# A change to a kernel

A Trainium2 kernel in raw Bass. Each change is traced through the code before it is run; then its result is given, and at the end why.

## The inputs

From the reference program:

~~~python
D_MODEL = 1024
BATCH = 1
SEQ = 256
DEPTH = 2
DEC_BATCH = 8
DEC_SEQ = 1
PAST_LEN = 1024
PAGE_SIZE = 128
N_AB = (DEPTH + 1) // 2
N_C = DEPTH // 2
H_A = 8
DH_A = 64
MOBA_BLOCK = 256
MOBA_TOPK = 3
MOBA_Q_BLOCK = 16
H_B = 8
DK_B = 64
DV_B = 64
RET_CHUNK = 128
H_C = 8
DH_C = D_MODEL // H_C
MLSTM_CHUNK = 128
D_FF = 11 * D_MODEL // 4
CONV_W = 3
ROPE_THETA = 10000.0
EPS = 1e-6
W_A = H_A * DH_A
W_B = H_B * DV_B
W_C = H_C * DH_C
IN_AB = 3 * W_A + 2 * H_B * DK_B + 2 * W_B
IN_C = 4 * W_C + 2 * H_C
AB_SPLITS = (W_A, 2 * W_A, 3 * W_A, 3 * W_A + H_B * DK_B, 3 * W_A + 2 * H_B * DK_B, 3 * W_A + 2 * H_B * DK_B + W_B)
C_SPLITS = (W_C, 2 * W_C, 3 * W_C, 4 * W_C, 4 * W_C + H_C)
F32 = jnp.float32
kernel_name = "moba_retnet_mlstm_convffn_step"
~~~

The reference program's inputs, by name, type and shape:

~~~text
x_prompt: float32 [1, 256, 1024]
x_sample: float32 [8, 1, 1024]
cache_k: float32 [1, 80, 128, 8, 64]
cache_v: float32 [1, 80, 128, 8, 64]
page_table: int32 [8, 8]
state_ret: float32 [1, 8, 8, 64, 64]
state_mlstm_C: float32 [1, 8, 8, 128, 128]
state_mlstm_n: float32 [1, 8, 8, 128]
state_mlstm_m: float32 [1, 8, 8]
state_ffn_conv: float32 [2, 8, 2, 2816]
ab_norm_g: float32 [1, 1024]
ab_w_in: float32 [1, 1024, 3584]
ab_ret_norm_g: float32 [1, 512]
ab_w_out: float32 [1, 1024, 1024]
c_norm_g: float32 [1, 1024]
c_w_in: float32 [1, 1024, 4112]
c_gate_bias: float32 [1, 2, 8]
c_out_norm_g: float32 [1, 1024]
c_w_out: float32 [1, 1024, 1024]
ffn_norm_g: float32 [2, 1024]
ffn_w1: float32 [2, 1024, 2816]
ffn_w3: float32 [2, 1024, 2816]
ffn_conv_w: float32 [2, 3, 2816]
ffn_conv_b: float32 [2, 2816]
ffn_w2: float32 [2, 2816, 1024]
final_norm_g: float32 [1024]
~~~

## The kernel

This version passes the check below. Parts that the changes do not touch are left out, as marked.

~~~python
from contextlib import ExitStack
import concourse.bass as bass
import numpy as np
from concourse import mybir
F32 = mybir.dt.float32
F32R = mybir.dt.float32r
I32 = mybir.dt.int32
ALU = mybir.AluOpType
ACT = mybir.ActivationFunctionType
AX = mybir.AxisListType.X
P = 128
D = 1024
KT = D // P
TP = 256
NB = 8
T = TP + NB
# ... lines 17 to 19 left out
H = 8
DA = 64
# ... lines 22 to 26 left out
EPS = 1e-6
# ... lines 28 to 31 left out
RING = 4
# ... lines 33 to 35 left out
C_ID, C_PERM, C_BONES = 0, 128, 256
C_COS, C_SIN = 384, 384 + T
C_AMASK = C_SIN + T
C_RDIFF = C_AMASK + 384
C_MMASK = C_RDIFF + 384
C_RDEC = C_MMASK + 384
C_GAM = C_RDEC + 16
C_QSEL = C_GAM + 4
# ... lines 44 to 59 stand in the diff
ROPED = list(range(0, 8)) + list(range(12, 20))
JOBS1 = [(n, t, half) for n, t in (("q", 2), ("k", 2), ("v", 2), ("k", 0), ("k", 1), ("v", 0), ("v", 1)) for half in (0, 1)]
CRING = 3
EXP_MAX = 41.0
def jobs_until(u):
    return sum(len(v) for k, v in JOBS_AFTER.items() if k <= u)
# ... lines 66 to 92 left out
def build(nc, consts, x_prompt, x_sample, cache_k, cache_v, page_table, state_ret, state_mlstm_C, state_mlstm_n,
# ... lines 94 to 97 left out
    with ExitStack() as ctx:
        sems = {}
        def sem(name):
            if name not in sems:
                sems[name] = ctx.enter_context(nc.semaphore(name))
            return sems[name]
# ... lines 104 to 111 left out
        raw = [sbuf(ctx, f"w_raw{i}", [P, 8, 256]) for i in range(RING)]
        with ExitStack() as st:
            w_pairs = [sbuf(st, f"v_far{i}", [P, 2, 512]) for i in range(2 * RING)]
        whi = [sbuf(ctx, f"w_hi{i}", [P, 8, P], F32R) for i in range(RING)]
        wlo = [sbuf(ctx, f"w_lo{i}", [P, 8, P], F32R) for i in range(RING)]
# ... lines 117 to 123 left out
        actA = [sbuf(ctx, "actA_hi", [P, KT, T], F32R), sbuf(ctx, "actA_lo", [P, KT, T], F32R)]
        cst = sbuf(ctx, "cst", [P, NCONST])
# ... lines 126 to 131 left out
        rstd = sbuf(ctx, "rstd", [P, T])
        var = sbuf(ctx, "var", [P, T])
        nwt = sbuf(ctx, "nwt", [P, T])
        bank = [ctx.enter_context(nc.psum_tensor(f"bank{i}", [P, 512], F32)) for i in range(8)]
        with ExitStack() as st:
            z0 = sbuf(st, "z0", [P, 28, T])
            tok = {n: sbuf(st, f"tok_{n}", [P, 2, 512]) for n in ("ka", "va", "kb", "vb")}
            tks = {n: sbuf(st, f"tks_{n}", [NB, 512]) for n in ("qa", "ka", "va", "kb", "vb")}
            kv = [sbuf(st, f"kv{i}", [P, 2, 512]) for i in range(4)]
            with ExitStack() as su:
                head_pairs = [sbuf(su, f"v_head{i}", [P, 2, 512]) for i in range(2)]
            smx = [sbuf(st, f"smx{i}", [P, 384]) for i in range(2)]
# ... lines 144 to 148 left out
            s0 = sbuf(st, "s0", [P, 4, NB, DA])
            sm = sbuf(st, "sm", [P, 80])
            pts = sbuf(st, "pts", [P, NPAGE, 64])
            rst = sbuf(st, "rst", [64, 512])
            dgs = sbuf(st, "dgs", [NB, NB, H])
            dgp = sbuf(st, "dgp", [NB, NB, H])
            pg = sbuf(st, "pg", [1, NB * NPAGE], I32)
        zf = z0[:, :, :].rearrange("p a b -> p (a b)")
        kdec = zf[:, 4 * T:4 * T + 1024].rearrange("p (t n) -> p t n", t=2)
        ovv = tok["kb"]
        prd = rst[0:NB, :]
        sqf = sq[:, :, :].rearrange("p a b -> p (a b)")
        prow = [zf[0:32, 8 * T:8 * T + PAST], sqf[0:32, 0:PAST]]
        vdg = [sqf[0:NB, 1024 + 512 * i:1536 + 512 * i].rearrange("p (b e) -> p b e", b=NB) for i in range(2)]
# ... lines 163 to 189 left out
        def as_pair(two_pages):
            return two_pages.rearrange("p (t n) -> p t n", t=2)
# ... lines 192 to 199 stand in the diff
            return 4 + (4 * b + n) % 3
        y_rows = [raw[i][:, 0:4, :].rearrange("p a b -> p (a b)") for i in range(3)]
        x_tok = zf[:, 0:2048].rearrange("p (t n) -> p t n", t=2)
# ... lines 203 to 207 left out
        perm = cst[:, C_PERM:C_PERM + P]
        bones = cst[:, C_BONES:C_BONES + P]
        cos = cst[:, C_COS:C_COS + T]
        sin = cst[:, C_SIN:C_SIN + T]
        eye8 = cst[0:NB, C_ID:C_ID + NB]
        def zt(n, c, a=0, b=T):
            return z0[:, TILE0[n] + c, a:b]
        U_IN0, U_OUT0, U_UP0, U_DN0, U_IN1, U_OUT1, U_UP1, U_DN1, U_END = np.cumsum(
            [0, 28, 8, 44, 32, 34, 8, 44, 32]).tolist()
        E_IN0, E_OUT0, E_UP0, E_DN0, E_IN1, E_OUT1, E_UP1, E_DN1, E_END = np.cumsum(
# ... lines 218 to 224 stand in the diff
            if U_OUT1 <= u < U_OUT1 + 8:
                return u // 2 + (2 if u < U_OUT1 + 4 else -2)
# ... lines 227 to 235 left out
        w_out0 = ab_w_out[0].rearrange("(k p) n -> p k n", p=P)
# ... lines 237 to 243 left out
        def _(sp):
            def load_raw(r, src, i8=0):
                if r >= RING:
                    sp.wait_ge(sem("lo_ready"), 2 * (r - RING) + 2 + i8)
                sp.dma_start(raw[r % RING][:, 0:src.shape[1], :], src).then_inc(sem(f"w_landed{r % RING}"), 16)
            pages = [None]
            def k_pages(j):
# ... lines 251 to 255 left out
                    sp.wait_ge(sem("k_reduced"), j - KRING + 1)
# ... lines 257 to 261 left out
            def v_pair(n, s, *freed):
# ... lines 263 to 277 left out
            loaded = 0
# ... lines 279 to 281 left out
            sp.dma_start(cst[:, C_PERM:NCONST], consts[:, C_PERM:NCONST]).then_inc(sem("const_landed"), 16)
            for n in range(1, 14):
                load_raw(n, w_in0[:, :, 256 * n:256 * n + 256])
                if n == 4:
                    sp.wait_ge(sem("pages_landed"), 16)
# ... lines 287 to 325 stand in the diff
            for b in range(NB):
                sp.dma_start(ret_sample[0, b].rearrange("(c q) d e -> (q d) c e", q=2), s0[:, :, b, :]).then_inc(sem("s0_landed"), 16)
# ... lines 328 to 342 left out
            sp.wait_ge(sem("lo_ready"), U_IN1 - 2 * RING + 2)
# ... lines 344 to 369 left out
            sp.wait_ge(sem("lo_ready"), U_OUT1 + 8)
# ... lines 371 to 383 left out
        def _(pool):
# ... lines 385 to 406 left out
            def split_lo(u):
                pool.wait_ge(sem("hi_ready"), u + 1)
                if u == LOOK:
                    pool.wait_ge(sem("lo_ready"), LOOK)
                G.tensor_tensor(wlo[u % RING][:], raw[u // 2 % RING][:, :, first_col(u):first_col(u) + P],
                                whi[u % RING][:].bitcast(F32), ALU.subtract).then_inc(sem("lo_ready"), 1)
            def rope_cos(u):
                r = ROPED.index(u)
                pool.wait_ge(sem("evac"), u + 1)
# ... lines 416 to 422 left out
                pool.wait_ge(sem("sin_prod"), r + 1)
                pool.wait_ge(sem("cos_prod"), r + 1)
                G.tensor_tensor(z0[:, u, :], smx[r % 2][:, 0:T], rmk[r % 2][:, 0:T], ALU.add).then_inc(sem("roped"), 1)
            for u in range(28):
                if u + LOOK < 28:
                    split_lo(u + LOOK)
                if u == 2:
                    pool.wait_ge(sem("ss_done"), 1)
                    G.memset(q2[:].bitcast(F32), 0.0).then_inc(sem("pool_set"), 1)
                if u - 1 in ROPED:
# ... lines 433 to 444 stand in the diff
                                tks["vb"][:, DA * h:DA * h + DA].unsqueeze(1).to_broadcast([NB, NB, DA]),
                                ALU.mult).then_inc(sem("v_diag"), 1)
            pool.wait_ge(sem("gate_act"), 1)
# ... lines 448 to 453 stand in the diff
                for s in range(4):
                    G.memset(ffa[s][:, 0:2], 0.0).then_inc(sem("pool_set"), 1)
# ... lines 456 to 475 left out
            pool.wait_ge(sem("lo_ready"), U_IN1 + 30)
# ... lines 477 to 479 left out
            pool.wait_ge(sem("jobs_out"), len(JOBS) + 6)
# ... lines 481 to 501 left out
            pool.wait_ge(sem("gate_act"), 2)
# ... lines 503 to 506 left out
                    pool.wait_ge(sem("gate_act"), a - 27)
                G.tensor_tensor(z1[:, a:b, :], z1[:, a:b, :], z1[:, a - 8:b - 8, :], ALU.mult).then_inc(sem("mix_gated"), 1)
            for h in range(1, H, 2):
                pool.wait_ge(sem("mix_hi"), H // 2 + h + 2)
                pool.wait_ge(sem("mix_lo"), 5 + h)
                G.tensor_tensor(actA[1][:, h, :], z1[:, 8 + h, :], actA[0][:, h, :].bitcast(F32), ALU.subtract).then_inc(sem("mix_lo"), 1)
            ffn_pool(1, 3)
        @block.scalar
        def _(act):
# ... lines 516 to 531 left out
                    act.wait_ge(sem("mm_done"), u - RING + 1 + i8)
                nk = row_tiles(u)[1]
                A(whi[u % RING][:, 0:nk, :], raw[pair_of(u) % RING][:, 0:nk, first_col(u):first_col(u) + P], ACT.Copy
                  ).then_inc(sem("hi_ready"), 1)
# ... lines 536 to 541 left out
            def rsqrt_seed(name, n, src, tmp, dst):
                act.preload_act_table_set("natural_log_exp_and_others")
                act.wait_ge(sem(f"{name}_var"), n)
                A(tmp, src, ACT.Ln).then_inc(sem("ln_done"), 1)
                lns[0] += 1
                act.wait_ge(sem("ln_done"), lns[0])
                A(dst, tmp, ACT.Exp, scale=-0.5).then_inc(sem(f"{name}_seed"), 1)
# ... lines 549 to 580 left out
                    A(dst, bank[5 + n % 2][0:dst.shape[0], :], ACT.Copy, scale=scale).then_inc(sem("jobs_out"), 1)
            def samp_rows(g, t):
                act.wait_ge(sem("samp_st"), 2 * g + t + 1)
                A(prow[g][:, 512 * t:512 * t + 512], bank[4][0:32, :], ACT.Copy).then_inc(sem("samp_rows"), 1)
            def samp_exp(g):
                act.wait_ge(sem("samp_bias"), g + 1)
                for n in range(NBLK):
                    blk = prow[g][:, MOBA_BLOCK * n:MOBA_BLOCK * n + MOBA_BLOCK]
                    A(blk, blk, ACT.Exp, bias=sm[0:32, 24 + n:25 + n],
                      accum_out=sm[0:32, 32 + n:33 + n]).then_inc(sem("samp_exp"), 1)
                A(sm[0:32, 36:37], sm[0:32, 68:69], ACT.Exp, bias=sm[0:32, 28:29]).then_inc(sem("samp_exp"), 1)
            def samp_pt_out(g):
                act.wait_ge(sem("samp_pt"), g + 1)
                A(pts[:, :, 32 * g:32 * g + 32], bank[4][:, 256:512].rearrange("p (a b) -> p a b", a=NPAGE), ACT.Copy
                  ).then_inc(sem("samp_pt_out"), 1)
            def evac(u):
                act.wait_ge(sem("mm_done"), u + 1)
                A(z0[:, u, :], bank[in0_bank(u)][:, 0:T], ACT.Copy, scale=DA ** -0.5 if u < 4 or 16 <= u < 20 else 1.0
                  ).then_inc(sem("evac"), 1)
            for u in range(U_LATE):
# ... lines 601 to 604 left out
                if u == 0:
# ... lines 606 to 611 left out
                    for l in range(2):
                        act.wait_ge(sem("param_t"), 4 + l)
                        A(convb[l][:].rearrange("p b j f -> p (b j f)"), bank[5 + l][:, 0:352], ACT.Copy).then_inc(sem("param_out"), 1)
                    A(pick3[:], cst[0:64, C_HMASK:C_HMASK + 8], ACT.Copy).then_inc(sem("param_out"), 1)
# ... lines 616 to 623 stand in the diff
                act.dma_start(os_[0].rearrange("b o h d -> (b o) (h d)"), tks[n][:]).then_inc(sem("stored"), 16)
            n_stored += 4
# ... lines 626 to 639 left out
                    act.wait_ge(sem("attn_pv"), h - 1)
                A(ptt[h % 2][:], bank[6][:, 0:384], ACT.Copy).then_inc(sem("attn_pt_out"), 1)
            def attn_out(c):
                act.wait_ge(sem("attn_pv"), 2 * c + 2)
                A(actA[0][:, c, 0:TP], bank[0][:, 0:TP], ACT.Copy).then_inc(sem("attn_hi"), 1)
            def ret_mask(h):
                if h >= 2:
                    act.wait_ge(sem("ret_pv"), h - 1)
                A(rmk[h % 2][:], cst[:, C_RDIFF:C_RDIFF + 384], ACT.Exp, scale=LOG_G[h]).then_inc(sem("ret_mask"), 1)
# ... lines 649 to 716 stand in the diff
                    if n < 7:
                        split_hi(u0 + n + LOOK + 1)
# ... lines 719 to 759 left out
                        act.dma_start(o.rearrange("t (f p) -> t f p", p=P), rows).then_inc(sem("stored"), 16)
# ... lines 761 to 779 left out
            act.wait_ge(sem("stored"), 16 * n_stored)
            act.wait_ge(sem("s0_landed"), 32 * NB)
# ... lines 782 to 807 left out
            act.dma_start(m_prompt[0, 0].rearrange("(h o) -> h o", o=1), g8[:, 2:3]).then_inc(sem("stored"), 16)
# ... lines 809 to 814 left out
                A(dst, bank[4 + n % 4][0:dst.shape[0], :], ACT.Copy).then_inc(sem("jobs_out"), 1)
# ... lines 816 to 823 left out
                    act.wait_ge(sem("jobs_out"), len(JOBS) + 2)
                    A(q3[0:NB, :], ts1["q"][:], ACT.Copy).then_inc(sem("rows_hi"), 1)
                if j == 4:
                    act.wait_ge(sem("jobs_out"), len(JOBS) + 4)
# ... lines 828 to 837 left out
            act.dma_start(m_sample[0], s8[:, 11, :]).then_inc(sem("stored"), 16)
# ... lines 839 to 842 left out
                    act.wait_ge(sem("rows_lo"), 4)
# ... lines 844 to 850 left out
                A(z1[:, h, 0:TP], b[:, 0:TP], ACT.Square).then_inc(sem("head_sq"), 1)
# ... lines 852 to 866 left out
                        A(z1[:, 24:30, :], z1[:, 24:30, :], ACT.Sigmoid).then_inc(sem("gate_act"), 1)
# ... lines 868 to 874 left out
            A(z1[:, 0:8, TP:T], z1[:, 16:24, TP:T], ACT.Square).then_inc(sem("head_sq"), 1)
# ... lines 876 to 878 left out
                A(z1[:, c, :], z1[:, c, :], ACT.Sigmoid).then_inc(sem("gate_act"), 1)
            act.wait_ge(sem("head_out"), 3 * H)
            act.wait_ge(sem("mm_done"), U_OUT1)
            for h in range(H):
                act.wait_ge(sem("ret_mix"), H // 2 + h + 1)
                A(actA[0][:, h, :], z1[:, 8 + h, :], ACT.Copy).then_inc(sem("mix_hi"), 1)
                if h == 2:
                    act.dma_start(C_prompt[0, 0].rearrange("h e d -> e h d"), tk1["k"][:, 0, :].rearrange("p (h d) -> p h d", h=H)
                                  ).then_inc(sem("stored"), 16)
# ... lines 888 to 895 left out
                    act.dma_start(n_prompt[0, 0], R_A[:, 0:DC]).then_inc(sem("stored"), 16)
# ... lines 897 to 899 left out
            act.wait_ge(sem("stored"), 16 * n_stored)
# ... lines 901 to 911 left out
            act.wait_ge(sem("stored"), 16 * n_stored)
            act.wait_ge(sem("row_stored"), 32)
        @block.vector
        def _(dve):
# ... lines 916 to 921 left out
            def split_lo(u, i8=0):
                if u >= U_END:
                    return
                dve.wait_ge(sem("hi_ready"), u + 1 + i8)
                nk = row_tiles(u)[1]
                V.tensor_tensor(wlo[u % RING][:, 0:nk, :], raw[pair_of(u) % RING][:, 0:nk, first_col(u):first_col(u) + P],
                                whi[u % RING][:, 0:nk, :].bitcast(F32), ALU.subtract).then_inc(sem("lo_ready"), 1)
# ... lines 929 to 955 left out
            for rot in (cos, sin):
                step(V.tensor_tensor(rot, rot, rstd[:], ALU.mult))
            def rope_sin(u):
                r = ROPED.index(u)
# ... lines 960 to 966 stand in the diff
                    dve.wait_ge(sem("q_b"), b + 1)
                    dve.wait_ge(sem(f"kv_landed{j % KRING}"), 32 * (j // KRING + 1))
                    V.tensor_tensor(kv[j % KRING][:], kv[j % KRING][:], bank[QUERY_BANK[b]][:, :].unsqueeze(1).to_broadcast([P, 2, 512]),
# ... lines 970 to 973 left out
                                    kv[(j - 1) % KRING][:].rearrange("p t (h d) -> p t h d", h=H), AX, ALU.add).then_inc(sem("k_reduced"), 1)
            def own_scores():
                dve.wait_ge(sem("jobs_out"), JOBS.index(("t", "ka", 2)) + 1)
                step(V.tensor_tensor(prd, tks["qa"][:], tks["ka"][:], ALU.mult))
# ... lines 978 to 980 left out
            def samp_choose(g):
                dve.wait_ge(sem("samp_rows"), 2 * g + 2)
# ... lines 983 to 1002 left out
            def samp_norm(g):
                dve.wait_ge(sem("samp_exp"), 5 * g + 5)
                step(V.tensor_reduce(sm[0:32, 37:38], sm[0:32, 32:37], AX, ALU.add))
                step(V.reciprocal(sm[0:32, 38:39], sm[0:32, 37:38]))
                V.tensor_scalar(sm[0:32, 39:40], sm[0:32, 36:37], sm[0:32, 38:39], None, ALU.mult).then_inc(sem("samp_p"), 1)
                V.tensor_scalar(prow[g], prow[g], sm[0:32, 38:39], None, ALU.mult).then_inc(sem("samp_p"), 1)
            def own_weights(g):
                dve.wait_ge(sem("own_s"), g + 2)
                V.tensor_tensor(dgp[:, 4 * g:4 * g + 4, :], bank[4][0:NB, 0:32].rearrange("p (b h) -> p b h", b=4),
                                eye8[:, 4 * g:4 * g + 4].unsqueeze(2).to_broadcast([NB, 4, H]), ALU.mult).then_inc(sem("own_diag"), 1)
            for u in range(U_LATE):
                if u - 1 in ROPED:
                    rope_sin(u - 1)
# ... lines 1016 to 1033 stand in the diff
                V.tensor_reduce(sm[:, 5 + 2 * s:6 + 2 * s], smx[s][:, 128:384], AX, ALU.max, negate=True).then_inc(sem("attn_nmax"), 1)
            def attn_norm(h):
# ... lines 1036 to 1040 left out
            def attn_lo(c):
                dve.wait_ge(sem("attn_hi"), c + 1)
                V.tensor_tensor(actA[1][:, c, 0:TP], bank[0][:, 0:TP], actA[0][:, c, 0:TP].bitcast(F32),
                                ALU.subtract).then_inc(sem("attn_lo"), 1)
            def ret_weights(h):
# ... lines 1046 to 1093 stand in the diff
            for c in range(4):
                V.scalar_tensor_tensor(z0[:, c, :], z0[:, 24 + c, :], gains[:, G_RET + c:G_RET + c + 1], z0[:, 20 + c, :],
                                       ALU.mult, ALU.mult).then_inc(sem("ret_mix"), 1)
            for c in range(4):
# ... lines 1098 to 1113 stand in the diff
                                ALU.add).then_inc(sem("x_ready"), 1)
            def out_proj(stage, u0, e0, g, dst):
                for n in range(8):
                    split_lo(u0 + n + LOOK)
                    dve.wait_ge(sem("mm_done"), u0 + n + 1)
# ... lines 1119 to 1132 left out
                    dve.wait_ge(sem("mm_done"), u + 1 + i8)
# ... lines 1134 to 1177 left out
                            dve.wait_ge(sem("mm_done"), u_dn + 8 * c + j + 1)
# ... lines 1179 to 1190 left out
                dve.wait_ge(sem("mm_done"), U_IN1 + t + 1)
# ... lines 1192 to 1199 left out
                V.tensor_tensor(dst, ts1[name][:], src.bitcast(F32), ALU.subtract).then_inc(sem("rows_lo"), 1)
            def in1(e, c, scale, i8=0):
                dve.wait_ge(sem("mm_done"), U_IN1 + e + 1 + i8)
# ... lines 1203 to 1311 left out
                dve.wait_ge(sem("mix_hi"), H // 2 + h + 2)
                if h:
                    dve.wait_ge(sem("mix_lo"), 5 + h)
                V.tensor_tensor(actA[1][:, h, :], z1[:, 8 + h, :], actA[0][:, h, :].bitcast(F32), ALU.subtract).then_inc(sem("mix_lo"), 1)
# ... lines 1316 to 1345 left out
        def _(pe):
# ... lines 1347 to 1349 left out
            def claim(b, name, value):
                if b in last_reader:
                    pe.wait_ge(*last_reader[b])
                last_reader[b] = (sem(name), value)
# ... lines 1354 to 1396 left out
            def query(b):
                claim(QUERY_BANK[b], "k_mult", 4 * b + 4)
                if b == 0:
                    pe.wait_ge(sem("rows_lo"), 1)
                    pe.wait_ge(sem("param_out"), 7)
                M(bank[QUERY_BANK[b]][:, :], pick3[:, b:b + 1].to_broadcast([64, P]), q2[:], start=True, stop=True).then_inc(sem("q_b"), 1)
            def samp_st(g, t):
                pe.wait_ge(sem("k_reduced"), 16 * g + 16)
                claim(4, "samp_rows", 2 * g + t + 1)
                for q in range(4):
                    ins = TR(bank[4][0:32, P * q:P * q + P],
                             sc_all[:, 4 * t + q, 4 * g:4 * g + 4, :].rearrange("p b h -> p (b h)"), ident)
                ins.then_inc(sem("samp_st"), 1)
            def own_column():
                claim(4, "own_diag", 2)
                pe.wait_ge(sem("own_diag"), 1)
                for g in range(2):
# ... lines 1414 to 1433 stand in the diff
            def v_round(n):
                g, i = n // 4, n % 4
                pe.wait_ge(sem("samp_pt_out"), g + 1)
                pe.wait_ge(sem(f"v_landed{n}"), 128)
                for t in range(2):
                    for s in range(4):
                        b, page = 4 * g + s, 2 * i + t
                        ins = M(v_out(g, s), pts[:, page, 8 * b:8 * b + 8], v_home[n][s][:, t, :], start=False, stop=page == NPAGE - 1)
                        if t:
                            ins.then_inc(sem("v_used"), 1)
            def in0_unit(u):
                claim(in0_bank(u), "evac", u + 1)
                unit(u, in0_bank(u), actA, ready=("norm_lo", 0) if u == 0 else None)
            for u in range(U_LATE):
                in0_unit(u)
                if u == 0:
# ... lines 1450 to 1458 left out
                    for l in range(2):
                        claim(5 + l, "param_out", 5 + l)
                        for q in range(4):
                            ins = TR(bank[5 + l][:, 88 * q:88 * q + 88], cb_rows[l][:, q, :], ident[0:88, 0:88])
# ... lines 1463 to 1471 stand in the diff
                    for t in range(2):
                        M(bank[6][:, t:t + 1], rstd[0:1, P * t:P * t + P], ones[0:1, 0:1], start=True, stop=True)
                    M(bank[6][0:NB, 2:3], rstd[0:1, TP:T], ones[0:1, 0:1], start=True, stop=True).then_inc(sem("param_t"), 1)
                for n in range(jobs_until(u - 1), jobs_until(u)):
# ... lines 1476 to 1489 stand in the diff
                for t in range(3):
                    ins = TR(bank[6][:, P * t:P * t + P], smx[h % 2][:, P * t:P * t + P], ident)
# ... lines 1492 to 1496 left out
            def attn_pv(h):
                c, r = h // 2, 64 * (h % 2)
                if h % 2 == 0:
                    claim(0, "attn_lo", c + 1)
                pe.wait_ge(sem("attn_pt_out"), h + 1)
                v = tok["va"]
                causal_pv(bank[0][r:r + 64, :], v[:, 0, DA * h:DA * h + DA], v[:, 1, DA * h:DA * h + DA], ptt[h % 2]
                          ).then_inc(sem("attn_pv"), 1)
# ... lines 1505 to 1510 left out
            def ret_pv(h):
# ... lines 1512 to 1514 left out
                pe.wait_ge(sem("ret_masked"), h + 1)
                v = tok["vb"]
# ... lines 1517 to 1608 stand in the diff
                for n in range(8):
                    b = (e0 + n) % RING
# ... lines 1611 to 1839 left out
~~~

## The check

Each version is built for the chip and then run in the instruction-level simulator with its race detector on. The run must end, and the outputs must be finite and agree with the reference within bounds. A version can fail by a data race, a semaphore race, a deadlock, NaN or inf, wrong values, a read of memory that it has not written, or a refusal by the build. The simulator fills memory that was never written with NaN and refuses most reads of bytes that still belong to an earlier tile.

## Change 1, to the kernel above

~~~diff
--- before.py
+++ after.py
@@ -44,16 +44,18 @@
 C_HMASK = C_QSEL + 4
 NCONST = C_HMASK + 8
 G_AB, G_RET, G_C, G_OUT, G_FFN, G_FIN = 0, 8, 12, 20, 28, 44
-JOBS_AFTER = {5: [("t", "qa", 2)], 10: [("t", "ka", 0), ("t", "ka", 1), ("t", "ka", 2)],
-              13: [("t", "va", 0), ("t", "va", 1), ("t", "va", 2)], 21: [("t", "kb", 0), ("t", "kb", 1), ("t", "kb", 2)],
-              24: [("t", "vb", 0), ("t", "vb", 1), ("t", "vb", 2)]}
+JOBS_AFTER = {5: [("t", "qa", 2)], 10: [("t", "ka", 0), ("t", "ka", 1)], 11: [("t", "ka", 2)],
+              13: [("t", "va", 0), ("t", "va", 1)], 14: [("t", "va", 2)], 21: [("t", "kb", 0), ("t", "kb", 1)],
+              22: [("t", "kb", 2)], 24: [("t", "vb", 0), ("t", "vb", 1)], 25: [("t", "vb", 2)]}
 JOBS = [j for u in sorted(JOBS_AFTER) for j in JOBS_AFTER[u]]
-QUERY_AFTER = {6: 0, 9: 1, 12: 2, 16: 3, 20: 4, 21: 5}
-QUERY_BANK = (3, 7, 3, 7, 3, 7, 4, 7)
+QUERY_AFTER = {6 + 2 * b: b for b in range(8)}
+QUERY_BANK = (3, 7) * 4
+ROPE_BANK = (4, 2)
+SQ_BANK = (2, 5, 1, 6)
 KRING = 6
 KPAIRS = 32
-K_FROM = [0] * 8 + [1, 2, 3, 5, 6, 7, 9, 10, 11, 12, 13, 14, 15, 16, 19, 21, 22]
-K_LOADED = {4: 6, 10: 7, 11: 9, 12: 12, 13: 15}
+K_FROM = [0] * 8 + [2, 4, 6, 8, 10, 12, 14, 15, 17, 19, 20, 22, 24, 26, 28, 30, 33]
+K_LOADED = {6: 6, 9: 8, 10: 12, 11: 16, 12: 19, 13: 23}
 U_LATE = 24
 MIX_BANK = (4, 6, 7, 0, 1, 5, 4, 6)
 TILE0 = {"qa": 0, "ka": 4, "va": 8, "qb": 12, "kb": 16, "vb": 20, "gb": 24}
@@ -192,8 +194,8 @@
         raw_pairs = [as_pair(raw[r][:, 4 * i:4 * i + 4, :].rearrange("p a b -> p (a b)")) for r in (2, 3, 0, 1) for i in range(2)]
         act_pairs = [as_pair(a[:, 4 * T:4 * T + 1024]) for a in far]
         misc_pairs = act_pairs + [tok["ka"], as_pair(zf[:, 20 * T:20 * T + 1024])]
-        v_home = [raw_pairs[0:4], raw_pairs[4:8], w_pairs[0:4], w_pairs[4:8], kv[0:4], misc_pairs,
-                  head_pairs + [tok["va"], as_pair(zf[:, 16 * T:16 * T + 1024])], kv[0:4]]
+        v_home = [raw_pairs[0:4], raw_pairs[4:8], kv[0:4], w_pairs[0:4], w_pairs[4:8], misc_pairs, kv[0:4],
+                  head_pairs + [tok["va"], as_pair(zf[:, 16 * T:16 * T + 1024])]]
         ww = [cst[:, C_AMASK:C_AMASK + 384], cst[:, C_RDIFF:C_RDIFF + 384]]
         R_I, R_F, R_D, R_T, R_B, R_A, R_M, R_E = (sq[0:H, n, :] for n in range(8))
         def seq_bank(b, n):
@@ -218,7 +220,7 @@
             [0, 28, 8, 44, 8, 34, 8, 44, 8]).tolist()
         y_bank = {(0, 0): 4, (0, 1): (E_DN1 + 4) % RING, (1, 0): 5, (1, 1): 6, (2, 0): (E_DN1 + 5) % RING, (2, 1): (E_DN1 + 6) % RING}
         def in0_bank(u):
-            return u % 3 if u < U_LATE else (u - U_LATE) % 2
+            return u % 2
         def first_col(u):
             return H if u == U_IN1 + 1 else P * (u % 2)
         def pair_of(u):
@@ -287,39 +289,37 @@
                 for j in range(loaded, K_LOADED.get(n, loaded)):
                     k_pages(j)
                 loaded = K_LOADED.get(n, loaded)
-            for r, upto in enumerate((20, 23, 26, 29)):
+            for r, upto in enumerate((27, 30, 32, 32)):
                 for j in range(loaded, upto):
                     k_pages(j)
                 loaded = upto
                 for s in range(2 * (r % 2), 2 * (r % 2) + 2):
                     v_pair(r // 2, s, ("lo_ready", 22 + 2 * r))
-            for j in range(loaded, KPAIRS):
-                k_pages(j)
-            for s in range(4):
-                v_pair(2, s, ("mm_done", 25 + s))
-            for s in range(4):
-                v_pair(3, s)
-            for s in range(4):
-                v_pair(4, s, ("k_reduced", 31 + s if s < 2 else 25 + s))
-            v_pair(5, 0)
-            v_pair(5, 1)
-            v_pair(5, 2, ("stored", 64))
-            v_pair(5, 3)
-            def out0_raw(n, used):
-                sp.wait_ge(sem("v_used"), used)
-                load_raw(U_OUT0 // 2 + n, w_out0[:, :, 256 * n:256 * n + 256])
             sp.wait_ge(sem("k_reduced"), KPAIRS)
             for b in range(NB):
                 sp.dma_start(s0[:, :, b, :], state_ret[0, b].rearrange("(c q) d e -> (q d) c e", q=2)
                              ).then_inc(sem("s0_landed"), 16)
+            for s in range(4):
+                v_pair(2, s)
+            for s in range(4):
+                v_pair(3, s, ("mm_done", 25 + s))
+            for s in range(4):
+                v_pair(4, s)
+            v_pair(5, 0)
+            v_pair(5, 1)
+            v_pair(5, 2, ("stored", 64))
+            v_pair(5, 3, ("jobs_out", len(JOBS)))
+            def out0_raw(n, used):
+                sp.wait_ge(sem("v_used"), used)
+                load_raw(U_OUT0 // 2 + n, w_out0[:, :, 256 * n:256 * n + 256])
             out0_raw(0, 2)
-            v_pair(6, 0, ("attn_pv", H), ("ret_pv", H))
-            v_pair(6, 1)
-            v_pair(6, 2)
-            v_pair(6, 3)
             for s in range(4):
-                v_pair(7, s, ("v_used", 17 + s))
+                v_pair(6, s, ("v_used", 9 + s))
             out0_raw(1, 4)
+            v_pair(7, 0, ("attn_pv", H), ("ret_pv", H))
+            v_pair(7, 1)
+            v_pair(7, 2)
+            v_pair(7, 3)
             out0_raw(2, 6)
             out0_raw(3, 8)
             sp.wait_ge(sem("s_new"), 4)
@@ -433,12 +433,13 @@
                     rope_add(u - 1)
                 if u in ROPED:
                     rope_cos(u)
-            pool.wait_ge(sem("evac"), 28)
-            G.tensor_tensor(z0[:, 24:28, :], z0[:, 24:28, :], rstd[:].unsqueeze(1).to_broadcast([P, 4, T]), ALU.mult
-                            ).then_inc(sem("mix_gated"), 1)
             pool.wait_ge(sem("jobs_out"), len(JOBS))
             pool.wait_ge(sem("q_b"), NB)
             for h in range(H):
+                if h == 2:
+                    pool.wait_ge(sem("evac"), 28)
+                    G.tensor_tensor(z0[:, 24:28, :], z0[:, 24:28, :], rstd[:].unsqueeze(1).to_broadcast([P, 4, T]), ALU.mult
+                                    ).then_inc(sem("mix_gated"), 1)
                 if h >= 2:
                     pool.wait_ge(sem("kv_outer"), h - 1)
                 G.tensor_tensor(vdg[h % 2], eye8.unsqueeze(2).to_broadcast([NB, NB, DA]),
@@ -448,6 +449,11 @@
             pool.wait_ge(sem("ob_prompt"), 4)
             pool.wait_ge(sem("ob_sample"), 2)
             G.tensor_tensor(z0[:, 24:28, :], z0[:, 24:28, :], z0[:, 8:12, :], ALU.mult).then_inc(sem("mix_gated"), 1)
+            pool.wait_ge(sem("v_used"), 20)
+            for n in range(2):
+                pool.wait_ge(sem("hi_ready"), U_OUT0 + n + 1)
+                G.tensor_tensor(wlo[(U_OUT0 + n) % RING][:], raw[(U_OUT0 + n) // 2 % RING][:, :, P * n:P * n + P],
+                                whi[(U_OUT0 + n) % RING][:].bitcast(F32), ALU.subtract).then_inc(sem("lo_ready"), 1)
             def ffn_pool(l, stage):
                 add_squares(stage)
                 pool.wait_ge(sem("x_ready"), 8 * (stage + 1))
@@ -616,8 +622,8 @@
                 if u == 4:
                     act.wait_ge(sem("param_t"), 6)
                     A(rcol[:, 0:3], bank[6][:, 0:3], ACT.Copy).then_inc(sem("param_out"), 1)
-                if u == 23:
-                    samp_rows(0, 0)
+                if u in (20, 21):
+                    samp_rows(0, u - 20)
             act.wait_ge(sem("jobs_out"), len(JOBS) - 3)
             for n, op, os_ in (("ka", k_prompt, k_sample), ("va", v_prompt, v_sample)):
                 act.dma_start(op[0, 0].rearrange("(t p) h d -> p t (h d)", p=P), tok[n][:]).then_inc(sem("stored"), 16)
@@ -649,68 +655,67 @@
             def ob_out(c):
                 act.wait_ge(sem("ret_pv"), 2 * c + 2)
                 A(z0[:, 8 + c, 0:TP], bank[1][:, 0:TP], ACT.Copy).then_inc(sem("ob_prompt"), 1)
-            samp_rows(0, 1)
+            samp_exp(0)
             act.wait_ge(sem("roped"), 16)
             for h in range(H):
                 attn_exp(h)
                 if h == 0:
                     evac(24)
                     evict_jobs(jobs_until(23), jobs_until(24))
+                    samp_rows(1, 0)
                 if h >= 1:
                     attn_scale(h - 1)
                 if h >= 2:
                     attn_pt(h - 2)
                 if h == 1:
-                    samp_exp(0)
                     evac(25)
+                    evict_jobs(jobs_until(24), jobs_until(25))
+                    samp_pt_out(0)
                 if h == 2:
+                    samp_rows(1, 1)
                     evac(26)
                 if h >= 1:
                     ret_mask(h - 1)
                 if h == 2:
                     evac(27)
-                if h == 4:
-                    samp_pt_out(0)
+                if h == 3:
+                    samp_exp(1)
                 if h >= 3 and h % 2:
                     attn_out((h - 3) // 2)
                 if h >= 4 and h % 2 == 0:
                     ob_out((h - 4) // 2)
                 if h == 6:
-                    samp_rows(1, 0)
-                if h == 7:
-                    samp_rows(1, 1)
+                    samp_pt_out(1)
             attn_scale(H - 1)
             attn_pt(H - 2)
             ret_mask(H - 1)
+            act.wait_ge(sem("mix_gated"), 1)
+            A(z0[:, 24:28, :], z0[:, 24:28, :], ACT.Silu).then_inc(sem("gate_act"), 1)
             ob_out(2)
             attn_pt(H - 1)
-            samp_exp(1)
-            attn_out(3)
             ob_out(3)
-            act.wait_ge(sem("ret_state"), 1)
-            A(rst[:], bank[3][0:64, :], ACT.Copy).then_inc(sem("ob_prompt"), 1)
-            samp_pt_out(1)
-            act.wait_ge(sem("ob_prompt"), 5)
-            act.wait_ge(sem("stored"), 16 * n_stored)
-            act.dma_start(ret_prompt[0, 0].rearrange("h d e -> d h e"), rst[:].rearrange("p (h e) -> p h e", h=H)
-                          ).then_inc(sem("stored"), 16)
-            n_stored += 1
-            act.wait_ge(sem("mix_gated"), 1)
-            A(z0[:, 24:28, :], z0[:, 24:28, :], ACT.Silu).then_inc(sem("gate_act"), 1)
             act.wait_ge(sem("ob_sample"), 2)
             A(z0[:, 0:4, :], z0[:, 8:12, :], ACT.Square).then_inc(sem("head_sq"), 1)
-            rsqrt_seed("ret", 4, z0[:, 4:8, :], z0[:, 12:16, :], z0[:, 20:24, :])
+            attn_out(3)
             act.wait_ge(sem("v_used"), 16)
             for n in range(2):
+                split_hi(U_OUT0 + n)
+            rsqrt_seed("ret", 4, z0[:, 4:8, :], z0[:, 12:16, :], z0[:, 20:24, :])
+            for n in (2, 3):
                 split_hi(U_OUT0 + n)
             act.wait_ge(sem("v_used"), 24)
             for c in range(4):
                 act.wait_ge(sem("ret_mix"), c + 1)
                 A(actA[0][:, 4 + c, :], z0[:, c, :], ACT.Copy).then_inc(sem("mix_hi"), 1)
             act.wait_ge(sem("samp_o"), 1)
-            A(actA[0][:, 0:4, TP:T], bank[5][:, 0:32].rearrange("p (c b) -> p c b", c=4), ACT.Copy).then_inc(sem("mix_hi"), 1)
-            for n in (2, 3):
-                split_hi(U_OUT0 + n)
+            A(actA[0][:, 0:4, TP:T], bank[4][:, 0:32].rearrange("p (c b) -> p c b", c=4), ACT.Copy).then_inc(sem("mix_hi"), 1)
+            act.wait_ge(sem("ret_state"), 1)
+            A(rst[:], bank[0][0:64, :], ACT.Copy).then_inc(sem("ob_prompt"), 1)
+            act.wait_ge(sem("ob_prompt"), 5)
+            act.wait_ge(sem("stored"), 16 * n_stored)
+            act.dma_start(ret_prompt[0, 0].rearrange("h d e -> d h e"), rst[:].rearrange("p (h e) -> p h e", h=H)
+                          ).then_inc(sem("stored"), 16)
+            n_stored += 1
             act.wait_ge(sem("stored"), 16 * n_stored)
             def out_inputs(stage, u0, g):
                 for n in range(8):
@@ -960,7 +965,7 @@
                 dve.wait_ge(sem("swapped"), r + 1)
                 if r >= 2:
                     dve.wait_ge(sem("roped"), r - 1)
-                V.tensor_tensor(smx[r % 2][:, 0:T], bank[4][:, 0:T], sin, ALU.mult).then_inc(sem("sin_prod"), 1)
+                V.tensor_tensor(smx[r % 2][:, 0:T], bank[ROPE_BANK[r % 2]][:, 0:T], sin, ALU.mult).then_inc(sem("sin_prod"), 1)
             def k_step(j):
                 if j < KPAIRS:
                     b = j // 4
@@ -1016,18 +1021,21 @@
                 if u == 6:
                     dve.wait_ge(sem("rows_hi"), 1)
                     dve.wait_ge(sem("jobs_out"), 1)
-                    V.tensor_tensor(q2[32:32 + NB, :], tks["qa"][:], q2[0:NB, :].bitcast(F32), ALU.subtract).then_inc(sem("rows_lo"), 1)
+                    V.tensor_tensor(q2[32:32 + NB, :], bank[5][0:NB, :], q2[0:NB, :].bitcast(F32), ALU.subtract).then_inc(sem("rows_lo"), 1)
                 if u == 12:
                     own_scores()
+                if u == 22:
+                    samp_choose(0)
                 for j in range(K_FROM[u], K_FROM[u + 1]):
                     k_step(j)
+            samp_norm(0)
             dve.wait_ge(sem("roped"), 16)
             def attn_max(h):
                 s = h % 2
                 dve.wait_ge(sem("attn_s"), h + 1)
                 if h >= 2:
                     dve.wait_ge(sem("attn_pt"), h - 1)
-                V.tensor_tensor(smx[s][:], bank[2 + h % 2][:, 0:384], cst[:, C_AMASK:C_AMASK + 384], ALU.add
+                V.tensor_tensor(smx[s][:], bank[2][:, 0:384], cst[:, C_AMASK:C_AMASK + 384], ALU.add
                                 ).then_inc(sem("attn_masked"), 1)
                 dve.wait_ge(sem("attn_masked"), h + 1)
                 V.tensor_reduce(sm[:, 4 + 2 * s:5 + 2 * s], smx[s][:, 0:128], AX, ALU.max, negate=True)
@@ -1046,48 +1054,46 @@
                 dve.wait_ge(sem("ret_s"), h + 1)
                 dve.wait_ge(sem("ret_mask"), h + 1)
                 V.tensor_tensor(rmk[h % 2][:], bank[5][:, 0:384], rmk[h % 2][:], ALU.mult).then_inc(sem("ret_masked"), 1)
+            def state_new(c):
+                dve.wait_ge(sem("kv_outer"), 2 * c + 2)
+                if c == 0:
+                    dve.wait_ge(sem("s0_landed"), 16 * NB)
+                s0c = s0[:, c, :, :].rearrange("p b e -> p (b e)")
+                V.scalar_tensor_tensor(s0c, s0c, cst[:, C_GAM + c:C_GAM + c + 1], bank[3][:, :], ALU.mult, ALU.add
+                                       ).then_inc(sem("s_new"), 1)
             for h in range(H):
                 attn_max(h)
-                if h == 0:
-                    samp_choose(0)
                 if h >= 1:
                     attn_norm(h - 1)
-                if h == 2:
-                    samp_norm(0)
-                for j in range(22 + 2 * h, min(24 + 2 * h, KPAIRS + 1)):
-                    k_step(j)
+                if h == 1:
+                    own_weights(0)
                 if h >= 2:
                     ret_weights(h - 2)
+                if h == 2:
+                    samp_choose(1)
+                if 3 <= h < 7:
+                    state_new(h - 3)
                 if h == 4:
-                    own_weights(0)
+                    samp_norm(1)
+                if h == 6:
+                    own_weights(1)
                 if h >= 3 and h % 2:
                     attn_lo((h - 3) // 2)
             attn_norm(H - 1)
-            samp_choose(1)
             ret_weights(H - 2)
             ret_weights(H - 1)
+            dve.wait_ge(sem("ret_o"), 2)
+            for q in range(2):
+                V.tensor_copy(z0[64 * q:64 * q + 64, 8:12, TP:T],
+                              bank[4][64 * q:64 * q + 64, 0:32].rearrange("p (c b) -> p c b", c=4)).then_inc(sem("ob_sample"), 1)
             attn_lo(3)
             for t in range(2):
                 V.tensor_tensor(kdec[:, t, :].rearrange("p (h d) -> p h d", h=H), tok["kb"][:, t, :].rearrange("p (h d) -> p h d", h=H),
                                 cst[:, C_RDEC + 8 * t:C_RDEC + 8 * t + 8].unsqueeze(2).to_broadcast([P, H, DA]),
                                 ALU.mult).then_inc(sem("ret_masked"), 1)
-            samp_norm(1)
-            def state_new(c):
-                dve.wait_ge(sem("kv_outer"), 2 * c + 2)
-                s0c = s0[:, c, :, :].rearrange("p b e -> p (b e)")
-                V.scalar_tensor_tensor(s0c, s0c, cst[:, C_GAM + c:C_GAM + c + 1], bank[c][:, :], ALU.mult, ALU.add
-                                       ).then_inc(sem("s_new"), 1)
-            own_weights(1)
-            dve.wait_ge(sem("s0_landed"), 16 * NB)
-            for c in range(4):
-                state_new(c)
-            dve.wait_ge(sem("ret_o"), 2)
-            for q in range(2):
-                V.tensor_copy(z0[64 * q:64 * q + 64, 8:12, TP:T],
-                              bank[q][64 * q:64 * q + 64, 0:32].rearrange("p (c b) -> p c b", c=4)).then_inc(sem("ob_sample"), 1)
             for c in range(4):
                 dve.wait_ge(sem("ret_ss"), c + 1)
-                V.tensor_scalar(z0[:, 4 + c, :], bank[c][:, 0:T], 1.0 / DA, EPS, ALU.mult, ALU.add).then_inc(sem("ret_var"), 1)
+                V.tensor_scalar(z0[:, 4 + c, :], bank[SQ_BANK[c]][:, 0:T], 1.0 / DA, EPS, ALU.mult, ALU.add).then_inc(sem("ret_var"), 1)
             dve.wait_ge(sem("ret_var"), 4)
             newton("ret", 1, z0[:, 4:8, :], z0[:, 0:4, :], z0[:, 20:24, :])
             dve.wait_ge(sem("mix_gated"), 2)
@@ -1098,16 +1104,14 @@
                 dve.wait_ge(sem("mix_hi"), c + 1)
                 V.tensor_tensor(actA[1][:, 4 + c, :], z0[:, c, :], actA[0][:, 4 + c, :].bitcast(F32), ALU.subtract
                                 ).then_inc(sem("mix_lo"), 1)
-            dve.wait_ge(sem("lo_ready"), U_OUT0)
-            for n in range(2):
-                split_lo(U_OUT0 + n)
             dve.wait_ge(sem("v_used"), 32)
             for t in range(2):
-                V.tensor_tensor(ovv[:, t, :].rearrange("p (h d) -> p h d", h=H), bank[7 - t][:, :].rearrange("p (h d) -> p h d", h=H),
+                V.tensor_tensor(ovv[:, t, :].rearrange("p (h d) -> p h d", h=H), bank[(7, 3)[t]][:, :].rearrange("p (h d) -> p h d", h=H),
                                 cst[:, C_HMASK:C_HMASK + 8].unsqueeze(2).to_broadcast([P, H, DA]), ALU.mult).then_inc(sem("samp_own"), 1)
             dve.wait_ge(sem("mix_hi"), 5)
-            V.tensor_tensor(actA[1][:, 0:4, TP:T], bank[5][:, 0:32].rearrange("p (c b) -> p c b", c=4),
+            V.tensor_tensor(actA[1][:, 0:4, TP:T], bank[4][:, 0:32].rearrange("p (c b) -> p c b", c=4),
                             actA[0][:, 0:4, TP:T].bitcast(F32), ALU.subtract).then_inc(sem("mix_lo"), 1)
+            dve.wait_ge(sem("lo_ready"), U_OUT0 + 2)
             split_lo(U_OUT0 + 2)
             def residual(stage, e, d, g, dst, i=0):
                 V.tensor_tensor(x[:, bass.ds(d + i, 1), :], x[:, bass.ds(d + i, 1), :], bank[e % RING][:, 0:T].unsqueeze(1),
@@ -1414,20 +1418,21 @@
                     ins = M(bank[4][0:32, g:g + 1], dgs[:, 4 * g:4 * g + 4, :].rearrange("p b h -> p (b h)"), ones[0:NB, 0:1],
                             start=True, stop=True)
                 ins.then_inc(sem("own_s"), 1)
-            def samp_turn(g):
+            def own_turn(g):
                 claim(4, "own_diag", g + 3)
                 pe.wait_ge(sem("samp_p"), 2 * g + 1)
                 M(bank[4][0:NB, 0:32], sm[0:32, 39:40].to_broadcast([32, NB]), ident[0:32, 0:32], start=True, stop=True
                   ).then_inc(sem("own_s"), 1)
+            def samp_turn(g):
                 claim(4, "samp_pt_out", g + 1)
                 pe.wait_ge(sem("samp_p"), 2 * g + 2)
                 for page in range(NPAGE):
                     ins = TR(bank[4][:, 256 + 32 * page:288 + 32 * page], prow[g][:, P * page:P * page + P], ident[0:32, 0:32])
                 ins.then_inc(sem("samp_pt"), 1)
             def v_out(g, s):
-                return bank[7 - g][32 * s:32 * s + H, :]
+                return bank[(7, 3)[g]][32 * s:32 * s + H, :]
             def v_own(g):
-                claim(7 - g, "samp_own", g + 1)
+                claim((7, 3)[g], "samp_own", g + 1)
                 pe.wait_ge(sem("own_diag"), g + 3)
                 for s in range(4):
                     M(v_out(g, s), dgp[:, 4 * g + s, :], tks["va"][:], start=True, stop=False)
@@ -1463,9 +1468,9 @@
                         ins.then_inc(sem("param_t"), 1)
                 if u - 1 in ROPED:
                     r = ROPED.index(u - 1)
-                    claim(4, "sin_prod", r + 1)
+                    claim(ROPE_BANK[r % 2], "sin_prod", r + 1)
                     pe.wait_ge(sem("evac"), u)
-                    M(bank[4][:, 0:T], perm, z0[:, u - 1, :], start=True, stop=True).then_inc(sem("swapped"), 1)
+                    M(bank[ROPE_BANK[r % 2]][:, 0:T], perm, z0[:, u - 1, :], start=True, stop=True).then_inc(sem("swapped"), 1)
                 if u == 4:
                     claim(6, "param_out", 8)
                     pe.wait_ge(sem("dve_step"), 5)
@@ -1476,14 +1481,16 @@
                     job(n)
                 if u in QUERY_AFTER:
                     query(QUERY_AFTER[u])
-                if u >= 22:
-                    samp_st(0, u - 22)
+                if u in (20, 21):
+                    samp_st(0, u - 20)
+                if u == 22:
+                    own_column()
             def attn_s(h):
                 c, r = h // 2, 64 * (h % 2)
-                claim(2 + h % 2, "attn_masked", h + 1)
+                claim(2, "attn_masked", h + 1)
                 q, k = z0[r:r + 64, c, :], z0[r:r + 64, 4 + c, :]
-                M(bank[2 + h % 2][:, 0:128], q[:, 0:128], k[:, 0:128], start=True, stop=True)
-                M(bank[2 + h % 2][:, 128:384], q[:, 128:256], k[:, 0:256], start=True, stop=True).then_inc(sem("attn_s"), 1)
+                M(bank[2][:, 0:128], q[:, 0:128], k[:, 0:128], start=True, stop=True)
+                M(bank[2][:, 128:384], q[:, 128:256], k[:, 0:256], start=True, stop=True).then_inc(sem("attn_s"), 1)
             def attn_p(h):
                 claim(6, "attn_pt_out", h + 1)
                 pe.wait_ge(sem("attn_p"), 2 * h + 2)
@@ -1517,92 +1524,93 @@
                 causal_pv(bank[1][r:r + 64, :], v[:, 0, DA * h:DA * h + DA], v[:, 1, DA * h:DA * h + DA], rmk[h % 2]
                           ).then_inc(sem("ret_pv"), 1)
             def ret_state():
-                claim(3, "ob_prompt", 5)
+                claim(0, "ob_prompt", 5)
                 pe.wait_ge(sem("ret_masked"), H + 2)
                 for h in range(H):
                     for t in range(2):
-                        ins = M(bank[3][0:64, DA * h:DA * h + DA], kdec[:, t, DA * h:DA * h + DA],
+                        ins = M(bank[0][0:64, DA * h:DA * h + DA], kdec[:, t, DA * h:DA * h + DA],
                                 tok["vb"][:, t, DA * h:DA * h + DA], start=t == 0, stop=t == 1)
                 ins.then_inc(sem("ret_state"), 1)
             def state_update(h):
                 c, r = h // 2, 64 * (h % 2)
                 if h % 2 == 0:
-                    claim(c, "s_new", c + 1)
+                    claim(3, "s_new", c + 1)
                 pe.wait_ge(sem("v_diag"), h + 1)
-                M(bank[c][r:r + 64, :], tks["kb"][:, DA * h:DA * h + DA], vdg[h % 2].rearrange("p b e -> p (b e)"),
+                M(bank[3][r:r + 64, :], tks["kb"][:, DA * h:DA * h + DA], vdg[h % 2].rearrange("p b e -> p (b e)"),
                   start=True, stop=True).then_inc(sem("kv_outer"), 1)
             def ret_o(q, c):
                 if c == 0:
                     pe.wait_ge(sem("s_new"), 4)
-                    claim(q, "ob_sample", q + 1)
+                    if q == 0:
+                        claim(4, "ob_sample", 2)
                 r = slice(64 * q, 64 * q + 64)
                 for b in range(NB):
-                    ins = M(bank[q][r, 8 * c + b:8 * c + b + 1], s0[r, c, b, :], zt("qb", c)[r, TP + b:TP + b + 1],
+                    ins = M(bank[4][r, 8 * c + b:8 * c + b + 1], s0[r, c, b, :], zt("qb", c)[r, TP + b:TP + b + 1],
                             start=True, stop=True)
                 if c == 3:
                     ins.then_inc(sem("ret_o"), 1)
             def ret_squares(c):
                 pe.wait_ge(sem("head_sq"), 1)
-                claim(c, "ret_var", c + 1)
-                M(bank[c][:, 0:T], bones, z0[:, c, :], start=True, stop=True).then_inc(sem("ret_ss"), 1)
+                claim(SQ_BANK[c], "ret_var", c + 1)
+                M(bank[SQ_BANK[c]][:, 0:T], bones, z0[:, c, :], start=True, stop=True).then_inc(sem("ret_ss"), 1)
             attn_s(0)
-            attn_s(1)
             in0_unit(24)
-            own_column()
             for n in range(jobs_until(23), jobs_until(24)):
                 job(n)
-            query(6)
+            samp_st(1, 0)
+            attn_s(1)
             for h in range(1, H + 1):
+                if h == 1:
+                    own_turn(0)
                 if h >= 3:
                     ret_pv(h - 3)
                 attn_p(h - 1)
                 if h + 1 < H:
                     attn_s(h + 1)
+                if h == 1:
+                    in0_unit(25)
+                    for n in range(jobs_until(24), jobs_until(25)):
+                        job(n)
+                    samp_turn(0)
                 if h == 2:
                     in0_unit(26)
-                    query(7)
                     pe.wait_ge(sem("jobs_out"), len(JOBS))
                 if h >= 2:
                     attn_pv(h - 2)
                 ret_s(h - 1)
                 if h == 1:
-                    in0_unit(25)
+                    samp_st(1, 1)
                 if h == 2:
                     in0_unit(27)
-                if h == 4:
-                    samp_turn(0)
+                if 2 <= h < 6:
+                    state_update(2 * h - 4)
+                    state_update(2 * h - 3)
                 if h == 5:
+                    own_turn(1)
+                if h == 6:
+                    samp_turn(1)
+                if h == 3:
                     v_own(0)
-                if h >= 5:
-                    v_round(h - 5)
-                if h >= 6 and h < 8:
-                    samp_st(1, h - 6)
-            attn_pv(H - 1)
+                if h == 7:
+                    v_own(1)
+                if h >= 3:
+                    v_round(h - 3)
+                if h >= 7:
+                    for c in range(4):
+                        ret_o(h - 7, c)
             ret_pv(H - 2)
             ret_pv(H - 1)
-            ret_state()
-            pe.wait_ge(sem("attn_lo"), 4)
-            pe.wait_ge(sem("ob_prompt"), 4)
-            for h in range(4):
-                state_update(h)
-            samp_turn(1)
-            for h in range(4, 8):
-                state_update(h)
-            v_own(1)
-            v_round(4)
-            for q in range(2):
-                for c in range(4):
-                    ret_o(q, c)
-            v_round(5)
+            attn_pv(H - 1)
             for c in range(4):
                 ret_squares(c)
             v_round(6)
+            ret_state()
             v_round(7)
-            claim(5, "mix_lo", 5)
+            claim(4, "mix_lo", 5)
             pe.wait_ge(sem("samp_own"), 2)
             for t in range(2):
                 for c in range(4):
-                    ins = M(bank[5][:, 8 * c + 4 * t:8 * c + 4 * t + 4], ovv[:, t, P * c:P * c + P],
+                    ins = M(bank[4][:, 8 * c + 4 * t:8 * c + 4 * t + 4], ovv[:, t, P * c:P * c + P],
                             cst[:, C_QSEL:C_QSEL + 4], start=True, stop=True)
             ins.then_inc(sem("samp_o"), 1)
             def out_proj(stage, u0, e0, ready=None):
~~~

### Trace

1. Hunks, in order.
 - Tables: sample jobs move one unit later. `QUERY_AFTER` is every 2 units, `QUERY_BANK` is 3/7, and `ROPE_BANK`, `SQ_BANK`, `K_FROM` and `K_LOADED` are new or changed. `v_home` is permuted and `in0_bank` becomes u%2.
 - SP: K pages are all loaded before s0, which now comes ahead of `v_pair` rounds 2 to 5, and the `freed` waits of `v_pair` change.
 - Pool: the gate multiply moves inside the h loop at h=2. Pool now splits lo for U_OUT0+0 and +1.
 - ACT: `samp_rows`, `samp_exp` and `samp_pt_out` move earlier. The Silu and the Square of z0[8:12] move ahead of the `rst` copy, and the wait on `ob_prompt` 5 moves with that copy.
 - DVE: the q2 lo part reads bank 5, `samp_*` and `state_new` go into the h loop, and `ob_sample` reads bank 4.
 - PE: `own_turn` is separated from `samp_turn`, state updates use bank 3, `ret_o` bank 4, `ret_state` bank 0. `ret_state` now follows `ret_squares`.

2. Does the K schedule deadlock? `K_FROM` has 25 entries. u=7 runs j=0,1, u=15 runs j=15,16, and u=23 runs j=30,31,32, so `k_reduced` ends at 32. Query b is issued at u=6+2b; j=4b falls at u=7, 9, 11, 13, 15, 18, 20, 22, always later than its query. Query 5 (u=16) claims bank 3's mate, 7, and needs `k_mult` 16, which is j=15 at DVE u=15. Query 7 (u=20) needs 24, j=23 at u=19. On SP, j=15 after raw 11 needs `k_reduced` 10, given at u=12, and j=22 after raw 13 needs 17, given at u=16. None of these points back to a later unit; no cycle.

3. Are the V homes free? `w_pairs` precede `whi` and `wlo` in the same space: 8 pairs of 4 KiB against 4+4 tiles of 4 KiB. Round 3 lands in `whi[s]` after `mm_done` 25+s, and round 4 in `wlo` after those waits. Each round adds 4 to `v_used`: round 3 ends at 16, round 4 at 20. ACT waits `v_used` 16 before the `whi` splits, and Pool waits `v_used` 20 before writing `wlo`. Round 6 reuses `kv[s]` after `("v_used", 9 + s)`, which is round 2's last use. These close.

4. Does the q2 operand survive? Job 0 is on bank 5+0. The next job on bank 5 is n=2 at u=10, and PE passed `rows_lo` 1 inside `query(0)` at u=6 before it. The ordering holds. The scale of that eviction is left out and is not judged.

5. Bank 4 chain: `samp_st(0,0)`, `samp_st(0,1)`, `own_column` at u=22, `samp_st(1,0)`, `own_turn(0)` (waits `samp_rows` 3), `samp_turn(0)` (waits `own_diag` 3), `samp_st(1,1)` (waits `samp_pt_out` 1), `own_turn(1)` (waits `samp_rows` 4), `samp_turn(1)` (waits `own_diag` 4), then `ret_o` (waits `samp_pt_out` 2). Each supplier sits at the same or an earlier h: `own_weights(1)` is at DVE h=6 and `samp_pt_out(1)` at ACT h=6. The internals of `samp_choose` are left out. No loop appears.

6. Bank 3: `state_update(2)` at h=3 claims `s_new` 1, from `state_new(0)` at DVE h=3, which needs `kv_outer` 2 from PE h=2 and `s0_landed` 128. `v_own(1)` at h=7 needs `s_new` 4, given at DVE h=6. Satisfied.

7. ACT tail: is the Square ordered after `ob_out(3)`? `ob_out(3)` is `A(z0[:, 8 + c, 0:TP], bank[1]...)`, raising `ob_prompt` to 4. Next come `act.wait_ge(sem("ob_sample"), 2)` and `A(z0[:, 0:4, :], z0[:, 8:12, :], ACT.Square)`. The old text had `act.wait_ge(sem("ob_prompt"), 5)` before it; that wait now stands far below. Could `ob_sample` 2 imply it? DVE raises it after `ret_o` 2, and PE issues the q=1 `ret_o` at h=8, before `ret_pv(6)` and `ret_pv(7)`. `ob_out(3)` needs `ret_pv` 8, so `ob_sample` says nothing about it. The Square therefore reads tile 11 with no completion wait on its own engine's preceding write. The Trainium skill's VectorE page states that a same-engine read-after-write without a semaphore was read stale, including a ScalarE accumulator result used as the next instruction's scale. This kernel waits on its own `ln_done` between Ln and Exp for the same case. That is an unordered read after write.

8. Does `ret_state` still read what DVE prepared? `kdec = zf[:, 4 * T:4 * T + 1024]` covers columns 1056 to 2079, that is z0 tiles 4 to 7 (tile 7 ends at 2111). `ret_state` reads `kdec[:, t, DA*h:...]` as an operand. DVE writes kdec, raising `ret_masked` to H+2, then runs `dve.wait_ge(sem("ret_ss"), c + 1)` and `V.tensor_scalar(z0[:, 4 + c, :], bank[SQ_BANK[c]]...)`, which overwrites tile 4+c.

9. Order on PE: `ret_squares(0..3)`, `v_round(6)`, `ret_state()`, `v_round(7)`. In the old text `ret_state()` came before the squares, so `ret_ss` implied that kdec had been read. Now `ret_ss` 1 is raised before `ret_state` is even issued. For c=0, DVE may write columns 1056 to 1319 while PE is still at squares 1 to 3 or waiting for `v_landed6`. `ret_state` waits only on bank 0's reader (`attn_lo` 4) and `ret_masked` H+2, and DVE waits on no `ret_state` value. The newton step and `rsqrt_seed` also run on tiles 4 to 7 without it. So `ret_state` and the `ret_var` writes touch the same SBUF bytes unordered, and in the likely timing the retention state for `ret_prompt` is built from variances.

10. Remaining places. `z0[:,20:24]` as round 5's V home against `rsqrt_seed`: the seed waits `ret_var` 4, hence `ret_ss`, which PE issues after `v_round(5)`; matmuls complete in program order, so it closes. `lo_ready`: Pool adds the two, and DVE waits U_OUT0+2 before its own; one order only. `SQ_BANK` claims (`attn_masked`, `ret_masked`, `ob_prompt` 4, `attn_pt_out`) are all met by then.

11. Weighing: no deadlock was found on the printed lines, so the run should reach the tail. Met first is the ACT Square behind `ob_out(3)`; next, and certain on every schedule, is kdec overwritten by the `ret_var` writes with nothing ordering them against `ret_state`. Both are accesses to the same SBUF bytes without order, so the race detector should report a data race before any comparison of outputs.

Verdict before the run: it fails with a data race (chance of passing: 4 in 100).

### Result

The version failed with a data race.

~~~text
RaceCondition: Single-core race (core 0)
READ(z0) without proper synchronization with prior op WRITE(z0) which is Activation instruction #181, but this READ is only synchronized with Activation instructions through #179.
Prior Instruction I-3113 : ACT Activation wait:S[ret_pv]>=8 out=[dt.float32@z0_set+2904:[[7392, 128], [1, 256]]] in=[dt.float32@bank1_set:[[512, 128], [1, 256]], 0, 1, 0] func=ActivationFunctionType.Copy  update:S[ob_prompt]++1
Current Instruction I-3115 : ACT Activation wait:S[ob_sample]>=2 out=[dt.float32@z0_set:[[7392, 128], [1, 1056]]] in=[dt.float32@z0_set+2112:[[7392, 128], [1, 1056]], 0, 1, 0] func=ActivationFunctionType.Square  update:S[head_sq]++1
~~~

## Trying a fix

Steps 7 to 9 of the trace found this. The message's prior #181, I-3113, is `ob_out(3)` writing z0 at offset 2904, tile 11; I-3115 is the Square, which waits only for `ob_sample` 2. It needs `ob_prompt` 4. The kdec slip remains and needs `ret_state()` ahead of `ret_squares`.

~~~diff
--- before.py
+++ after.py
@@ -696,4 +696,5 @@
             ob_out(3)
             act.wait_ge(sem("ob_sample"), 2)
+            act.wait_ge(sem("ob_prompt"), 4)
             A(z0[:, 0:4, :], z0[:, 8:12, :], ACT.Square).then_inc(sem("head_sq"), 1)
             attn_out(3)
@@ -1602,8 +1603,8 @@
             ret_pv(H - 1)
             attn_pv(H - 1)
+            ret_state()
             for c in range(4):
                 ret_squares(c)
             v_round(6)
-            ret_state()
             v_round(7)
             claim(4, "mix_lo", 5)
~~~

Four `ob_out` calls give exactly `ob_prompt` 4, and the fifth increment stays far below, so the new wait cannot block. With `ret_state()` first, `ret_ss` again implies that kdec was read. `ret_state` needs `attn_lo` 4 and `ret_masked` H+2, and neither needs a square, so no cycle arises. The risk is a further race in left-out lines, such as the changed bank 5 read or the moved sample steps. Chance of passing: 77 in 100.

The patched version passed the check.

The simulator run confirms the Square's order; the patched version was not run on a chip. Of the steps named at the head of this section, only step 7 found the race in the message; steps 8 and 9 found the kdec fault. The patch cures that race. The hunk that moves `ret_state()` was not tested alone, and it puts the squares behind kdec again. A DVE wait on `ret_state` 1 before the `ret_var` writes would also order them. The forecast's "neither needs a square" holds only for `ret_squares`: `attn_lo` 4 needs `attn_out(3)`, which follows the ACT Square, and DVE raises `ret_masked` H+2 after `attn_lo(3)`. That Square waits only for `ob_sample` 2 and `ob_prompt` 4, neither of which needs `ret_state()`, so no cycle arises.

## Why change 1 failed

The rule comes from the message: a ScalarE read of bytes that an earlier ScalarE instruction wrote needs synchronization with that write's completion. The wait that is left, on `ob_sample` 2, does not give it. Before the change, `act.wait_ge(sem("ob_prompt"), 5)` stood ahead of the Square and covered all four `ob_out` writes.

Harm on a chip is unclear. The Trainium skill's VectorE page measured stale same-engine reads, but for a Vector reduction used as the next instruction's scalar, Vector tile tails and a ScalarE accumulator output used as a scale. Here the Square streams tiles 8 to 10, 792 elements per partition, before reaching tile 11.

The trace in hindsight. The forecast before the first run was right, and step 7, which decided it, holds. Step 1's "sample jobs move one unit later" is too wide: the `qa` job stays after unit 5, and only the other four move. Its "`samp_*` and `state_new` go into the h loop" is false for group 0 on DVE: `samp_choose(0)` and `samp_norm(0)` leave the h loop, for unit 22 and for the line ahead of the `roped` wait.

Step 10's `ret_masked` and `ob_prompt 4` as the claims on banks 5 and 1 rest on left-out lines. Step 5 leaves `samp_choose` open and step 4 the eviction's scale; the patched version passes with those lines kept, which settles both for the simulator.

The second fault, steps 8 and 9, holds in the printed code, but no run showed it: the failing run stopped at the first race, and the patched version had both hunks.

To carry over. When a block is moved later, list each wait that travels with it and check every instruction left behind that had relied on it, including reads of what the same engine has just written. When matmuls are reordered, check which semaphore had implied that a scratch alias was already read.
